# A change to a kernel

A Trainium2 kernel in raw Bass. Each change is traced through the code before it is run; then its result is given, and at the end why.

## The inputs

From the reference program:

~~~python
D_MODEL = 1024
BATCH = 1
SEQ = 256
DEPTH = 1
CHUNK = 64
M_HEADS = 4
M_HEAD_DIM = D_MODEL // M_HEADS
M_WIDTH = M_HEADS * M_HEAD_DIM
CONV_K = 4
SGU_BLOCK = 128
SGU_GROUPS = 4
SGU_WIDTH = D_MODEL
SGU_GROUP_DIM = SGU_WIDTH // SGU_GROUPS
D_FF = 2816
PROJ_SIZES = (M_WIDTH, M_WIDTH, M_WIDTH, M_WIDTH, M_HEADS, M_HEADS, 2 * SGU_WIDTH, D_MODEL, D_MODEL)
N_PROJ = 4 * M_WIDTH + 2 * M_HEADS + 2 * SGU_WIDTH + 2 * D_MODEL
RMS_EPS = 1e-6
LN_EPS = 1e-5
DEPTH_2 = 2
N_EVEN = (DEPTH_2 + 1) // 2
N_ODD = DEPTH_2 // 2
N_SUB = 3
FFN_RES = 0.5
D_FF_2 = ((8 * D_MODEL // 3 + 127) // 128) * 128
POOL_WINDOWS = (2, 4, 8, 16)
POOL_GROUPS = len(POOL_WINDOWS)
POOL_DIM = D_MODEL // 2
POOL_GROUP_DIM = POOL_DIM // POOL_GROUPS
D_SSM = D_MODEL
SSD_HEADDIM = 64
SSD_HEADS = D_SSM // SSD_HEADDIM
SSD_GROUPS = 2
D_STATE = 128
CONV_DIM = D_SSM + 2 * SSD_GROUPS * D_STATE
SSD_CHUNK = 128
IN_AB = POOL_DIM + D_SSM + CONV_DIM + SSD_HEADS
OUT_AB = POOL_DIM + D_SSM
def setup_inputs(seed=0):
    out = dict(first_inputs(seed))
    for name, value in second_inputs(seed + 1).items():
        if name != "x":
            out[name + "_2"] = value
    return out
def setup_inputs(seed=0):
    import zlib
    import numpy as np
    out = dict(_drawn_inputs(seed))
    spreads = {}
    factors = {'mlstm_conv_b': 8.0,
     'mlstm_b_igate': 8.0,
     'mlstm_head_norm_g': 4.352,
     'sgu_norm_g': 4.095,
     'sgu_norm_b': 8.0,
     'ffn2_norm_g': 3.075,
     'pool_scale_2': 7.122,
     'ssd_conv_b_2': 8.0,
     'ssd_d_2': 8.0,
     'ssd_norm_g_2': 4.354,
     'mla_q_norm_g_2': 8.0,
     'mla_kv_norm_g_2': 8.0}
    for name, (base, spread) in spreads.items():
        noise = np.random.default_rng([zlib.crc32(name.encode()), seed]).standard_normal(out[name].shape)
        drawn = base * np.exp(spread * noise) if base else spread * noise
        out[name] = __import__('jax').numpy.asarray(drawn.astype(out[name].dtype))
    for name, factor in factors.items():
        out[name] = (out[name] * factor).astype(out[name].dtype)
    return out
~~~

## The kernel

This version passes the check below. Parts that the changes do not touch are left out, as marked.

~~~python
import numpy as np
import concourse.bass as bass
from concourse import mybir
from contextlib import ExitStack
P = 128
T = 256
W = T + 2
D = 1024
KD = D // P
DFF = 2816
STEPS = DFF // 256
BLK = 2048
SLOTS = 3
HEADS_M, DH_M = 4, 256
SGU_G = 4
SSD_H, SSD_P = 16, 64
MLA_H, NOPE, ROPE = 16, 64, 32
DQ = NOPE + ROPE
NEG = -1.0e30
RMS_EPS, LN_EPS = 1e-6, 1e-5
FFN_BLOCKS = 3 * STEPS
MIX1_IN, MIX1_OUT = 32, 4
MIX2_IN, MIX2_OUT = 12, 6
MIX3_IN, MIX3_UQ, MIX3_UKV, MIX3_OUT = 4, 8, 2, 4
PHASES = [("ffn", 0, FFN_BLOCKS), ("mix1", 0, MIX1_IN + MIX1_OUT), ("ffn", 1, FFN_BLOCKS), ("final", 0, 0),
          ("ffn", 2, FFN_BLOCKS), ("mix2", 0, MIX2_IN + MIX2_OUT), ("ffn", 3, FFN_BLOCKS),
# ... lines 27 to 33 stand in the diff
          ("b_i", 1), ("b_f", 1), ("head_g", 8), ("sgu_bs", 128), ("mod_b", 144), ("norm_g2", 48),
          ("pool_scale", 4), ("conv_w2", 48), ("conv_b2", 12), ("dt_bias", 1), ("a_log", 1), ("ssd_d", 8),
          ("ssd_g", 8), ("q_g", 6), ("kv_g", 2), ("g_final2", 8), ("c", 8), ("w_if", 512), ("w_dt", 128),
          ("w_krope", 768), ("pool_w", 512), ("sgu_wT", 512)]
CONSTS = [("ident", 128), ("maskT", 128), ("ones", 128), ("rope_perm", 96), ("inv_freq", 1),
          ("pool_fix", 64), ("row_of3", 16)]
def offsets(table):
    at, o = {}, 0
    for name, width in table:
        at[name] = (o, o + width)
        o += width
    return at, o
def build_program(nc, a_x, a_pos, a_stream, a_mod, a_params, a_consts, a_sgu, a_out, phases=PHASES):
    F32, F32R, I32 = mybir.dt.float32, mybir.dt.float32r, mybir.dt.int32
    ALU, ACT, AX = mybir.AluOpType, mybir.ActivationFunctionType, mybir.AxisListType
    ds = bass.ds
    P_AT, P_N = offsets(PARAMS)
    C_AT, C_N = offsets(CONSTS)
    first_block, b0 = [], 0
    for _, _, nb in phases:
        first_block.append(b0)
        b0 += nb
    N_BLOCKS = b0
    N_GROUPS = sum(MOD_GROUPS[i] for kind, i, _ in phases if kind == "ffn")
    with ExitStack() as ctx:
        def sb(name, shape, dt=F32):
            return ctx.enter_context(nc.sbuf_tensor(name, shape, dt))
        sems = {}
        def sem(name):
            if name not in sems:
                sems[name] = ctx.enter_context(nc.semaphore(name))
            return sems[name]
        raw = sb("raw", [P, SLOTS, BLK])
        whi = sb("whi", [P, SLOTS, BLK], F32R)
        wlo = sb("wlo", [P, SLOTS, BLK], F32R)
        mod_raw = sb("mod_raw", [P, 2, BLK])
        mod_acc = sb("mod_acc", [P, D])
        mod_tab = sb("mod_tab", [P, 144])
        fold = sb("fold", [P, 32])
        ident_b = sb("ident_b", [P, P], mybir.dt.bfloat16)
        mask_b = sb("mask_b", [P, P], mybir.dt.bfloat16)
        row_parts = sb("row_parts", [96, T], mybir.dt.bfloat16)
        row_of3 = sb("row_of3", [96, 16], mybir.dt.bfloat16)
        c_act = sb("c_act", [P, KD])
        x = sb("x", [P, KD, T])
        xm_wide = sb("xm", [P, KD, W])
        xm = xm_wide[:, :, 0:T]
        sum_cols = sb("sum_cols", [P, KD, 2])
        gmod = sb("gmod", [P, KD])
        gres = sb("gres", [P, KD])
        xh = sb("xh", [P, KD, T], F32R)
        xl = sb("xl", [P, KD, T], F32R)
        std = sb("std", [P, T])
        rstd = sb("rstd", [P, T])
        params = sb("params", [P, P_N])
        consts = sb("consts", [P, C_N])
        cos96 = sb("cos96", [P, T])
        sin96 = sb("sin96", [P, T])
        perm4 = sb("perm4", [P, P])
        rows = sb("rows", [P, 5, T])
        rstats = sb("rstats", [P, 2, 12])
        cols = sb("cols", [P, 72])
        def region(**tensors):
            with ExitStack() as here:
                return [here.enter_context(nc.sbuf_tensor(name, shape, dt)) for name, (shape, dt) in tensors.items()]
        gate, hid, hid_hi, hid_lo, mod_turned, mod_part = region(
            gate=([P, 2, T], F32), hid=([P, 2, T], F32), hid_hi=([P, 2, 2, T], F32R), hid_lo=([P, 2, 2, T], F32R),
            mod_turned=([P, 32, 32], F32), mod_part=([P, 5, 32], F32))
        bank = [ctx.enter_context(nc.psum_tensor(f"bank{i}", [P, 512], F32)) for i in range(8)]
        ACC = bank[0:4]
        GATE, UP, STAT, MODP = bank[4:8]
        def pair(b):
            return b[:, :].rearrange("p (m t) -> p m t", m=2)
        def prm(name):
            lo, hi = P_AT[name]
            return params[:, lo:hi]
        def cst(name):
            lo, hi = C_AT[name]
            return consts[:, lo:hi]
        ident, ones = cst("ident"), cst("ones")
# ... lines 114 to 123 left out
                act.wait_ge(sem("w_used"), n0 - SLOTS + 1 + per * i)
# ... lines 125 to 137 left out
                return None
            return first_block[n] + 1
        halves_index, n_halves = {}, 0
        for n in range(len(phases)):
            if norm_block(n) is not None:
                halves_index[n] = n_halves
                n_halves += 1
        def act_split_halves(act, n):
            if n >= len(phases) or norm_block(n) is None:
                return
            b = norm_block(n)
            s = slot_of(b)
            act.wait_ge(sem(f"w_loaded{s}"), 16 * use_of(b) + 16)
            if b >= SLOTS:
                act.wait_ge(sem("w_used"), b - SLOTS + 1)
            act.activation(whi[:, s, 0:H], raw[:, s, 0:H], ACT.Copy).then_inc(sem("w_half_ready"), 1)
            act.activation(whi[:, s, H:BLK], raw[:, s, H:BLK], ACT.Copy).then_inc(sem("w_hi_ready"), 1)
        def dve_split_half(dve, n, half):
            if norm_block(n) is None:
                return
            b = norm_block(n)
            s = slot_of(b)
            if half == 0:
                dve.wait_ge(sem("w_half_ready"), halves_index[n] + 1)
                dve.tensor_tensor(wlo[:, s, 0:H], raw[:, s, 0:H], whi[:, s, 0:H].bitcast(F32), ALU.subtract)
                return
            c0, c1 = ((H, 3 * H // 2), (3 * H // 2, BLK))[half - 1]
            dve.wait_ge(sem("w_hi_ready"), b + 1)
            ins = dve.tensor_tensor(wlo[:, s, c0:c1], raw[:, s, c0:c1], whi[:, s, c0:c1].bitcast(F32), ALU.subtract)
            if half == 2:
                ins.then_inc(sem("w_lo_ready"), 1)
        PASSES = ((0, 0), (0, 1), (1, 0))
        def pe_in(pe, n0, out, i=0, per=0, first_pass_waits=None, beside=None):
            s = slot_of(n0)
            pe.wait_ge(sem("w_lo_ready"), n0 + 1 + per * i)
            if first_pass_waits is not None:
                for part in range(2):
                    for k in range(KD):
                        pe.wait_ge(sem(("xn_rounded", "xn_split")[part]), first_pass_waits + k + 1)
                        for m in range(2):
                            c = k * 256 + m * P
                            for w in ((whi, wlo) if part == 0 else (whi,)):
                                last = pe.matmul(out[:, m, :], w[:, s, c:c + P], (xh, xl)[part][:, k, :],
                                                 start=(part == 0 and k == 0 and m == 0 and w is whi),
                                                 stop=(part == 1 and k == KD - 1), skip_group_check=True)
                last.then_inc(sem("w_used"), 1)
                return
            for m in range(2):
                for k in range(KD):
                    for j, (wp, ap) in enumerate(PASSES):
                        last = pe.matmul(out[:, m, :], (whi, wlo)[wp][:, s, k * 256 + m * P:k * 256 + m * P + P],
                                         (xh, xl)[ap][:, k, :], start=(k == 0 and j == 0), stop=(k == KD - 1 and j == 2))
                    if beside is not None and k % 4 == 3 and (m, k) != (1, 7):
                        beside(2 * m + k // 4)
            last.then_inc(sem("w_used"), 1)
            if beside is not None:
                beside(3)
        def pe_apart(pe, out):
            pe.matmul(out, ident_b[:, :], ident_b[:, :], start=True, stop=True, skip_group_check=True)
        def pe_tok(pe, n0, out):
            s = slot_of(n0)
            pe.wait_ge(sem("w_lo_ready"), n0 + 1)
            for tt in range(2):
                for k in range(KD):
                    for j, (wp, ap) in enumerate(PASSES):
                        last = pe.matmul(out[:, tt, :], (xh, xl)[ap][:, k, tt * P:tt * P + P],
                                         (whi, wlo)[wp][:, s, k * 256:k * 256 + 256],
                                         start=(k == 0 and j == 0), stop=(k == KD - 1 and j == 2))
            last.then_inc(sem("w_used"), 1)
        def pe_out(pe, n0, hi, lo, first, last_block, i=0, per=0, acc=ACC, banks_free=None, between=None, beside=None):
            s = slot_of(n0)
            pe.wait_ge(sem("w_lo_ready"), n0 + 1 + per * i)
            for d in range(KD):
                if d == 4 and between is not None:
                    between()
                if d == 4 and banks_free is not None:
                    pe.wait_ge(sem(banks_free[0]), banks_free[1])
                for kt in range(2):
                    for j, (wp, ap) in enumerate(PASSES):
                        c = kt * D + d * P
                        mm = pe.matmul(pair(acc[d // 2])[:, d % 2, :], (whi, wlo)[wp][:, s, c:c + P],
                                       (hi, lo)[ap][:, kt, :], start=(first and d % 2 == 0 and kt == 0 and j == 0),
                                       stop=(last_block and kt == 1 and j == 2), skip_group_check=True)
                if last_block and d + 1 in [hi for _, hi in X_TILES[:-1]]:
                    mm.then_inc(sem("acc_ready"), 1)
                if beside is not None and d in (1, 3, 5):
                    beside(d // 2)
            mm.then_inc(sem("w_used"), 1)
            if beside is not None:
                beside(3)
        def dve_residual(dve, n, r, last, scale=None, gain=None, acc=ACC):
            dve_split_half(dve, next_stage(n), 0)
            for b, (k0, k1) in enumerate(X_TILES):
                if b < X_STEPS - 1:
                    dve.wait_ge(sem("acc_ready"), (X_STEPS - 1) * r + b + 1)
                else:
                    dve.wait_ge(sem("w_used"), last + 1)
                if gain is None:
                    dve.scalar_tensor_tensor(out=x[:, k0:k1, :], in0=pair(acc[k0 // 2])[:, k0 % 2:k0 % 2 + k1 - k0, :],
                                             scalar=scale, in1=x[:, k0:k1, :], op0=ALU.mult, op1=ALU.add)\
                       .then_inc(sem("x_updated"), 1)
                else:
                    for k in range(k0, k1):
                        ins = dve.scalar_tensor_tensor(out=x[:, k, :], in0=pair(acc[k // 2])[:, k % 2, :],
                                                       scalar=gain[:, k:k + 1], in1=x[:, k, :], op0=ALU.mult, op1=ALU.add)
                    ins.then_inc(sem("x_updated"), 1)
                if next_stage(n) in pair_index and b in PAIRS_BEHIND:
                    for p in PAIRS_BEHIND[b]:
                        dve_pair(dve, next_stage(n), p)
        def next_stage(n):
            return n + 2 if phases[n + 1][0] == "final" and n + 2 < len(phases) else n + 1
# ... lines 249 to 255 stand in the diff
        def act_norm(act, n, split=True, shift=None):
            ni = norm_index[n]
            act.activation(std[:, 8:9], cols[:, 64:65], ACT.Sqrt)
            for b, (k0, k1) in enumerate(X_TILES):
                if n == 0:
                    act.wait_ge(sem(f"x_loaded{k0 // 4}"), 16)
                else:
                    act.wait_ge(sem("x_updated"), X_STEPS * (last_stage(n) + 1) - X_STEPS + b + 1)
                act.activation(xm[:, k0:k1, :], x[:, k0:k1, :], ACT.Square, scale=D ** -0.5).then_inc(sem("x_squared"), 1)
            if n == 0:
                act.wait_ge(sem("w_loaded_part"), 16)
                act.activation(whi[:, 0, 0:H], raw[:, 0, 0:H], ACT.Copy).then_inc(sem("w_half_ready"), 1)
            if n == AFTER_FINAL:
                act.wait_ge(sem("final_step"), 2)
                act.activation(std[:, 0:4], std[:, 0:4], ACT.Sqrt).then_inc(sem("std_ready"), 1)
            else:
                act.wait_ge(sem("x_summed"), ni + 1)
                act.activation(std[:, 0:2], STAT[:, T:T + 2], ACT.Sqrt, bias=cols[:, 64:65]).then_inc(sem("std_ready"), 1)
            if n == 0:
                act.wait_ge(sem("w_loaded0"), 16)
                act.activation(whi[:, 0, H:BLK], raw[:, 0, H:BLK], ACT.Copy).then_inc(sem("w_hi_ready"), 1)
            if split:
                for k in range(KD):
                    act.wait_ge(sem("xn_ready"), 8 * split_index[n] + k + 1)
                    if shift is None:
                        ins = act.activation(xh[:, k, :], xm[:, k, :], ACT.Copy)
                    else:
                        ins = act.activation(xh[:, k, :], xm[:, k, :], ACT.Identity, bias=shift[:, k:k + 1])
                    ins.then_inc(sem("xn_rounded"), 1)
        def pe_keep_warm(pe, n, count):
# ... lines 286 to 300 stand in the diff
            pe.wait_ge(sem("sum_cols_ready"), 2)
            for b, (k0, k1) in enumerate(X_TILES):
                pe.wait_ge(sem("x_squared"), X_STEPS * ni + b + 1)
                for k in range(k0, k1):
                    for tt in range(2):
                        c = T + 2 * tt
                        mm = pe.matmul(STAT[:, c:c + 2], xm[:, k, tt * P:tt * P + P], sum_cols[:, k, :],
                                       start=(k == 0 and tt == 0), stop=(k == KD - 1), skip_group_check=True)
            mm.then_inc(sem("x_summed"), 1)
        def pe_norm(pe, n):
            ni = norm_index[n]
            if n == 0:
                pe.wait_ge(sem("eps_ready"), 4)
            else:
                pe.wait_ge(sem("silu_done"), STEPS * sum(kind == "ffn" for kind, _, _ in phases[:n]))
            if n == AFTER_FINAL:
                pe_both_sums(pe, n)
            else:
                pe_sums(pe, n)
            if n == 0:
                pe.wait_ge(sem("consts_loaded"), 32)
                pe.wait_ge(sem("masks_ready"), 3)
            pe_keep_warm(pe, n, 15 if n == AFTER_FINAL else 10)
            pe.wait_ge(sem("rstd_ready"), ni + 1)
            for tt in range(2):
                c = tt + 2 if n == AFTER_FINAL else tt
                mm = pe.matmul(STAT[:, tt * P:tt * P + P], rstd[:, c:c + 1].to_broadcast([P, P]), ident,
                               start=(tt == 0), stop=True, skip_group_check=True)
            mm.then_inc(sem("rstd_spread"), 1)
            if n == AFTER_FINAL:
                for tt in range(2):
                    mm = pe.matmul(MODP[:, tt * P:tt * P + P], rstd[:, tt:tt + 1].to_broadcast([P, P]), ident,
                                   start=(tt == 0), stop=True, skip_group_check=True)
                mm.then_inc(sem("final_step"), 1)
            if phases[n][0] != "final":
                pe_keep_warm(pe, n, 18)
        def dve_norm(dve, n, g, shift=None, split=True):
            ni = norm_index[n]
            dve_split_half(dve, n, 1 if n else 0)
            if n == AFTER_FINAL:
                dve.wait_ge(sem("x_summed"), ni + 1)
                dve.tensor_scalar(std[:, 0:2], STAT[:, T:T + 4:2], RMS_EPS, None, ALU.add).then_inc(sem("final_step"), 1)
                dve.wait_ge(sem("final_step"), 1)
                dve.scalar_tensor_tensor(out=std[:, 2:4], in0=std[:, 0:2], scalar=RMS_EPS, in1=STAT[:, T + 1:T + 4:2],
                                         op0=ALU.mult, op1=ALU.add).then_inc(sem("final_step"), 1)
            c = 4 if n == AFTER_FINAL else 2
            dve.wait_ge(sem("std_ready"), ni + 1)
            dve.reciprocal(rstd[:, 0:c], std[:, 0:c]).then_inc(sem("rstd_ready"), 1)
            if n == 0:
                dve_split_half(dve, n, 1)
            dve_split_half(dve, n, 2)
            dve.wait_ge(sem("rstd_spread"), ni + 1)
            dst = xm if split else x
            for k in range(KD):
                ins = dve.scalar_tensor_tensor(out=dst[:, k, :], in0=x[:, k, :], scalar=g[:, k:k + 1],
                                               in1=STAT[:, 0:T], op0=ALU.mult, op1=ALU.mult)
                if split:
                    ins.then_inc(sem("xn_ready"), 1)
                elif k + 1 in [k1 for _, k1 in X_TILES]:
                    ins.then_inc(sem("x_updated"), 1)
            if not split:
                return
            if phases[n][0] in ("mix2", "mix3"):
                dve.tensor_copy(xm_wide[:, :, T:W], shift.unsqueeze(2).to_broadcast([P, KD, 2])).then_inc(sem("shift_column"), 1)
            for k in range(KD):
                dve.wait_ge(sem("xn_rounded"), 8 * split_index[n] + k + 1)
                if shift is None:
                    ins = dve.tensor_tensor(xl[:, k, :], xm[:, k, :], xh[:, k, :].bitcast(F32), ALU.subtract)
                else:
                    ins = dve.scalar_tensor_tensor(out=xl[:, k, :], in0=xm[:, k, :], scalar=shift[:, k:k + 1],
                                                   in1=xh[:, k, :].bitcast(F32), op0=ALU.add, op1=ALU.subtract)
                ins.then_inc(sem("xn_split"), 1)
            if n in MOD_OF:
                layer, j = MOD_OF[n]
                dve.wait_ge(sem("x_updated"), X_STEPS * (last_stage(n) + 1))
                dve.tensor_scalar(gres[:, :], mod_col(layer, j + 2), 1.0 if j == 3 else 0.5, None,
                                  ALU.mult).then_inc(sem("gres_ready"), 1)
            dve_gain(dve, next_stage(n))
        def dve_final_inside(dve):
            g = prm("g_final")
            dve.wait_ge(sem("final_step"), 3)
            for k in range(KD):
                ins = dve.scalar_tensor_tensor(out=x[:, k, :], in0=x[:, k, :], scalar=g[:, k:k + 1], in1=MODP[:, 0:T],
                                               op0=ALU.mult, op1=ALU.mult)
                if k + 1 in [k1 for _, k1 in X_TILES]:
                    ins.then_inc(sem("x_updated"), 1)
        AFTER_FINAL = 4
        norm_index = {n: n - (n > 3) for n in range(len(phases)) if n != 3}
        pair_index = {n: i for i, n in enumerate(n for n in norm_index if n != AFTER_FINAL)}
        split_index = {}
        for n, (kind, idx, _) in enumerate(phases):
# ... lines 392 to 427 left out
        def pe_ffn(pe, n, f, groups):
# ... lines 429 to 434 left out
            pe_apart(pe, STAT[:, 0:P])
            pe_in(pe, F0 + 1, pair(UP))
            def step(q, i, apart):
# ... lines 438 to 440 left out
                if apart:
                    pe_apart(pe, STAT[:, 0:P])
# ... lines 443 to 446 left out
            def mod_fold():
                pe.wait_ge(sem("mod_summed"), group0[f] + groups)
                pe.wait_ge(sem("fold_ready"), 1)
                if n == AFTER_FINAL:
                    pe.wait_ge(sem("x_updated"), X_STEPS * n)
                for r in range(4):
                    parts = mod_part[:, 0:groups, :].rearrange("p g (j r) -> p r g j", r=4)[:, r]
                    mm = pe.matmul(MODP[32 * r:32 * r + 32, 0:8 * groups].rearrange("p (g j) -> p g j", j=8), fold[:, :], parts,
                                   start=True, stop=True, skip_group_check=True)
# ... lines 456 to 476 left out
                act.wait_ge(sem("w_used"), gate_block + 1 + per * i)
# ... lines 478 to 492 left out
        def dve_ffn(dve, n, f, groups):
# ... lines 494 to 506 left out
                dve.wait_ge(sem("w_used"), up_block + 1 + per * i)
# ... lines 508 to 537 left out
            def turns(lo, hi, with_mod):
                g0 = group0[f]
                with dve.Fori(lo, hi) as i:
# ... lines 541 to 565 left out
        MIX_ACC = (STAT, MODP, GATE, UP)
# ... lines 567 to 574 left out
        def dve_conv(dve, name, src, dst, w, t0, done):
            step = 0
            for s in range(1, 4):
                for m in range(2):
# ... lines 579 to 581 left out
                    elif s > 1:
# ... lines 583 to 595 left out
        def pe_row(pe, out, h, c0, c1, start):
            return pe.matmul(out, row_of3[:, h:h + 1].to_broadcast([96, P]), row_parts[:, c0:c1], start=start, stop=True,
                             skip_group_check=True)
        def pe_mask(pe, out, which):
            lhsT, rhs = (ident_b, mask_b) if which == "maskT" else (mask_b, ident_b)
            return pe.matmul(out, lhsT[:, :], rhs[:, :], start=False, stop=True, skip_group_check=True)
# ... lines 602 to 605 left out
        _, merged_hi, _, merged_lo = region(
# ... lines 607 to 611 left out
        def pe_mix1(pe, n, _):
            F0 = first_block[n]
            pe_norm(pe, n)
            def blk(j, **kw):
                if 2 <= j < 10:
                    pe.wait_ge(sem("m1_conv"), 6 * (j - 1))
                elif j >= 10:
# ... lines 619 to 621 left out
            def gates():
                for k in range(KD):
                    mm = pe.matmul(MODP[0:64, 0:T], prm("w_if")[:, k * 64:k * 64 + 64], xm[:, k, :],
                                   start=(k == 0), stop=(k == KD - 1))
                mm.then_inc(sem("m1_gates"), 1)
            def ccols():
                pe.wait_ge(sem("m1_row"), 13)
                for tt in range(2):
                    mm = pe.matmul(STAT[:, 4 * tt:4 * tt + 4], rows[0:4, 0, tt * P:tt * P + P], ident[0:4, 0:4],
                                   start=True, stop=True)
                mm.then_inc(sem("m1_ccols"), 1)
            def head_a(h):
# ... lines 634 to 637 left out
                for st in range(2):
                    for k in range(2):
                        mm = pe.matmul(ACC[0][:, 256 * st:256 * st + T - P * st], qk[:, 8 + 2 * h + k, st * P:st * P + P],
                                       qk[:, 2 * h + k, st * P:T], start=(st == 0 and k == 0), stop=(k == 1),
                                       skip_group_check=True)
# ... lines 643 to 651 left out
            def head_b(h):
# ... lines 653 to 656 left out
                pe.matmul(ACC[3][:, 0:T], ones, p[:, 0:T], start=True, stop=False, skip_group_check=True)
                pe.matmul(ACC[3][:, P:T], ones, p[:, 256:384], start=False, stop=True, skip_group_check=True)
                pe.matmul(ACC[3][:, T:2 * T], row_pick(4, h), rows[0:4, 3, :], start=False, stop=True,
                          skip_group_check=True).then_inc(sem("m1_den"), 1)
                for e in range(2):
                    c = h * DH_M + e * P
                    pe.matmul(ACC[2][:, e * T:e * T + T], v_tok[:, 0, c:c + P], p[:, 0:T], start=(e == 0), stop=False,
                              skip_group_check=True)
                    mm = pe.matmul(ACC[2][:, e * T + P:e * T + T], v_tok[:, 1, c:c + P], p[:, 256:384], start=False,
                                   stop=True, skip_group_check=True)
                mm.then_inc(sem("m1_num"), 1)
            def means():
                pe.wait_ge(sem("m1_p"), 4)
                pe.wait_ge(sem("m1_e_ready"), 8)
                for h in range(HEADS_M):
                    pe.wait_ge(sem("m1_h_paired"), h + 1)
                    pe.matmul(pair(ACC[h // 2])[:, h % 2, :], ones, xm[:, 4 + h, :], start=True, stop=True)\
                      .then_inc(sem("m1_mean"), 1)
            def variances():
                for h in range(HEADS_M):
                    pe.wait_ge(sem("m1_squares_paired"), h + 1)
                    for tt in range(2):
                        c = 2 * h + tt
                        mm = pe.matmul(ACC[2][:, c:c + 1], xm[:, 2 * h, tt * P:tt * P + P], ones[:, 0:1],
                                       start=(h == 0 and tt == 0), stop=True, skip_group_check=True)
                mm.then_inc(sem("m1_var"), 1)
            def spread():
                pe.wait_ge(sem("m1_inv"), 1)
                for h in range(HEADS_M):
                    for tt in range(2):
                        c = 2 * h + tt
                        mm = pe.matmul(pair(ACC[2 + h // 2])[:, h % 2, tt * P:tt * P + P],
                                       cols[:, 32 + c:33 + c].to_broadcast([P, P]), ident,
                                       start=(h % 2 == 0 and tt == 0), stop=True, skip_group_check=True)
                    if h % 2 == 1:
                        mm.then_inc(sem("m1_spread"), 1)
            def sgu():
# ... lines 694 to 697 left out
                for c in range(KD):
                    for nb in range(2):
                        out = pair(ACC[c // 2])[:, c % 2, nb * P:nb * P + P]
                        pe.matmul(out, sgu_v[:, nb, c * P:c * P + P], prm("sgu_wT")[:, (c // 2) * P:(c // 2) * P + P],
                                  start=True, stop=False, skip_group_check=True)
# ... lines 703 to 729 left out
        def act_mix1(act, n, _):
# ... lines 731 to 748 left out
            def head_a(h):
# ... lines 750 to 754 left out
                for st in range(2):
                    c0, c1 = 256 * st, 256 * st + T - P * st
                    act.activation(e1[:, h % 2, c0:c1], ACC[1][:, c0:c1], ACT.Exp,
                                   bias=cols[:, 4 * st + h:4 * st + h + 1]).then_inc(sem("m1_e_ready"), 1)
# ... lines 759 to 763 left out
            def blk(j):
# ... lines 765 to 768 left out
                    act.wait_ge(sem("w_used"), F0 + j + 1)
# ... lines 770 to 778 left out
                act.wait_ge(sem("w_used"), F0 + j + 1)
# ... lines 780 to 782 left out
                elif j < 16:
                    act.activation(sgu_v[:, :, c:c + 256], bank_j, ACT.Gelu).then_inc(sem("m1_evac"), 1)
                else:
                    if j == 16:
                        for tt in range(2):
                            act.wait_ge(sem("m1_sgu_var"), tt + 1)
                            act.activation(cols[:, 20 + tt:21 + tt], cols[:, 17 + 2 * tt:18 + 2 * tt], ACT.Sqrt,
                                           bias=cols[:, 65:66]).then_inc(sem("m1_sgu_std"), 1)
# ... lines 791 to 793 left out
                    elif j < 24:
                        dst, f = pre[:, j % 2], ACT.Sigmoid
                    elif j < 28:
# ... lines 797 to 806 left out
            def round_merged(b):
                act.wait_ge(sem("m1_merged"), b + 1)
                act.activation(merged_hi[:, 2 * b:2 * b + 2, :], xm[:, 2 * b:2 * b + 2, :], ACT.Copy)\
                   .then_inc(sem("m1_rounded"), 1)
            act_split(act, F0 + 2)
            for j in range(MIX1_IN):
# ... lines 813 to 821 left out
                if j == MEAN_AFTER:
                    for h in range(HEADS_M):
                        act.wait_ge(sem("m1_centred"), h + 1)
                        act.activation(xm[:, 2 * h:2 * h + 2, :], qk[:, 2 * h:2 * h + 2, :], ACT.Square)\
                           .then_inc(sem("m1_squared"), 1)
                if j == VAR_AFTER:
                    act.wait_ge(sem("m1_var"), 1)
                    act.activation(cols[:, 24:32], ACC[2][:, 0:8], ACT.Sqrt, scale=1.0 / DH_M, bias=cols[:, 65:66])\
# ... lines 830 to 836 left out
        def dve_mix1(dve, n, _):
# ... lines 838 to 874 left out
            def sgu_stats():
                for tt in range(2):
# ... lines 877 to 882 left out
                    dve.bn_aggr(cols[:, 16 + 2 * tt:18 + 2 * tt], st).then_inc(sem("m1_sgu_var"), 1)
            def sgu_norm(step):
# ... lines 885 to 887 left out
                if i == 0:
                    dve.wait_ge(sem("m1_sgu_std"), tt + 1)
                    dve.reciprocal(cols[:, 22 + tt:23 + tt], cols[:, 20 + tt:21 + tt]).then_inc(sem("m1_sgu_step"), 1)
                    dve.wait_ge(sem("m1_sgu_step"), 3 * tt + 1)
                    dve.tensor_scalar(v, v, cols[:, 16 + 2 * tt:17 + 2 * tt], cols[:, 22 + tt:23 + tt], ALU.subtract,
                                      ALU.mult).then_inc(sem("m1_sgu_step"), 1)
                elif i == 1:
# ... lines 895 to 900 left out
            def blk(j):
# ... lines 902 to 904 left out
                elif 20 <= j < 24:
# ... lines 906 to 909 left out
                elif j >= 28:
# ... lines 911 to 927 left out
            def merge(b):
# ... lines 929 to 932 left out
                dve.tensor_tensor(xm[:, k:k + 2, :], pair(ACC[b]), gsu[:, k:k + 2, :], ALU.mult).then_inc(sem("m1_sum"), 1)
                dve.wait_ge(sem("m1_sum"), b + 1)
                dve.tensor_tensor(xm[:, k:k + 2, :], xm[:, k:k + 2, :], qk[:, k:k + 2, :], ALU.add)\
                   .then_inc(sem("m1_merged"), 1)
            def merged_rest(b):
                dve.wait_ge(sem("m1_rounded"), b + 1)
                dve.tensor_tensor(merged_lo[:, 2 * b:2 * b + 2, :], xm[:, 2 * b:2 * b + 2, :],
                                  merged_hi[:, 2 * b:2 * b + 2, :].bitcast(F32), ALU.subtract).then_inc(sem("m1_split"), 1)
            dve_split(dve, F0 + 2)
            for j in range(MIX1_IN):
# ... lines 943 to 950 left out
                if j == CCOLS_AFTER:
                    dve.wait_ge(sem("m1_ccols"), 1)
                    dve.tensor_copy(cols[:, 0:8], STAT[:, 0:8]).then_inc(sem("m1_cols"), 1)
# ... lines 954 to 959 left out
                if j == MEAN_AFTER - 1:
                    for h in range(HEADS_M):
                        dve.wait_ge(sem("m1_h"), h + 1)
                        dve.tensor_tensor(xm[:, 4 + h, :], qk[:, 2 * h, :], qk[:, 2 * h + 1, :], ALU.add)\
# ... lines 964 to 973 left out
                if j == VAR_AFTER - 1:
                    for h in range(HEADS_M):
                        dve.wait_ge(sem("m1_squared"), h + 1)
                        dve.tensor_tensor(xm[:, 2 * h, :], xm[:, 2 * h, :], xm[:, 2 * h + 1, :], ALU.add)\
                           .then_inc(sem("m1_squares_paired"), 1)
                if j == VAR_AFTER:
                    dve.wait_ge(sem("m1_std"), 1)
                    dve.reciprocal(cols[:, 32:40], cols[:, 24:32]).then_inc(sem("m1_inv"), 1)
# ... lines 982 to 998 left out
        POOLED = (MODP, STAT)
# ... lines 1000 to 1003 left out
        def pe_mix2(pe, n, _):
            F0 = first_block[n]
            pe_norm(pe, n)
            def blk(j, **kw):
                if 2 <= j < 8:
                    pe.wait_ge(sem("m2_conv"), 6 * (j - 1))
                elif j >= 8:
# ... lines 1011 to 1036 left out
            def columns():
                pe.wait_ge(sem("m2_row"), 9)
                for r in range(2):
                    for tt in range(2):
                        mm = pe.matmul(STAT[:, 32 * r + 16 * tt:32 * r + 16 * tt + 16],
# ... lines 1042 to 1050 left out
            def cb_products():
                pe.wait_ge(sem("m2_silu"), 6)
                for g in range(2):
                    pe.wait_ge(sem("m2_x_tok"), g + 1)
                    pe.matmul(ACC[g][:, 0:T], xbc[:, 8 + g, 0:P], xbc[:, 10 + g, :], start=True, stop=True,
                              skip_group_check=True)
                    pe.matmul(ACC[g][:, 256:384], xbc[:, 8 + g, P:T], xbc[:, 10 + g, P:T], start=False, stop=True,
                              skip_group_check=True).then_inc(sem("m2_cb"), 1)
            def pool():
                pe.wait_ge(sem("m2_cols"), 2)
                pe.wait_ge(sem("m2_pool_d"), 1)
                for g in range(4):
                    mm = pe.matmul(pair(POOLED[g // 2])[:, g % 2, :], prm("pool_w")[:, g * P:g * P + P], xm[:, g, :],
# ... lines 1064 to 1077 left out
            def pair_of_heads(k):
# ... lines 1079 to 1084 left out
                for tt, (c0, c1) in enumerate(((0, 256), (256, 384))):
                    for half in range(2):
                        h, r0 = 2 * k + half, 64 * half
                        mm = pe.matmul(out[r0:r0 + 64, tt * P:T], x_tok[:, tt, h * 64:h * 64 + 64], p2[:, h % 4, c0:c1],
                                       start=(tt == 0), stop=(tt == 1), skip_group_check=True)
# ... lines 1090 to 1102 left out
            for b in range(MIX2_OUT):
                if b < 2:
# ... lines 1105 to 1107 left out
                    hi, lo = cat_hi[:, 2 * b:2 * b + 2, :], cat_lo[:, 2 * b:2 * b + 2, :]
                else:
                    pe.wait_ge(sem("m2_split"), b - 1)
                    hi, lo = xh[:, 2 * b - 4:2 * b - 2, :], xl[:, 2 * b - 4:2 * b - 2, :]
                pe_out(pe, F0 + MIX2_IN + b, hi, lo, b == 0, b == MIX2_OUT - 1, acc=MIX_ACC, beside=beside(MIX2_IN + b))
# ... lines 1113 to 1116 left out
        def act_mix2(act, n, _):
# ... lines 1118 to 1120 left out
            def row_chain():
                act.wait_ge(sem("m2_dt"), 1)
                act.activation(cols[0:16, 67:68], MODP[0:16, T:T + 1], ACT.Identity, bias=prm("dt_bias")[0:16, :])\
                   .then_inc(sem("shift_column"), 1)
                act.wait_ge(sem("shift_column"), 2)
                act.activation(r[0:16, 0, :], MODP[0:16, 0:T], ACT.Identity, bias=cols[0:16, 67:68])\
# ... lines 1127 to 1137 left out
                    act.wait_ge(sem("w_used"), F0 + j + 1)
# ... lines 1139 to 1147 left out
                act.wait_ge(sem("w_used"), F0 + j + 1)
# ... lines 1149 to 1151 left out
            def head(h):
# ... lines 1153 to 1157 left out
                for st in range(2):
                    c0, c1 = 256 * st, 256 * st + T - P * st
                    a = NEG_A + 16 * st + h
                    act.activation(e2[:, h % 2, c0:c1], ACC[h % 2][:, c0:c1], ACT.Exp, bias=cols[:, a:a + 1])\
# ... lines 1162 to 1186 left out
            def squares(b):
                act.wait_ge(sem("m2_gated"), b + 1)
                act.activation(zs[:, 2 * b:2 * b + 2, :], xm[:, 2 * b:2 * b + 2, :], ACT.Square)\
                   .then_inc(sem("m2_squared"), 1)
            def root(g):
                act.wait_ge(sem("m2_var"), g + 1)
                act.activation(e2[:, g, 0:T], ACC[g][:, 0:T], ACT.Sqrt, scale=1.0 / 512, bias=cols[:, 64:65])\
                   .then_inc(sem("m2_std"), 1)
            def round_heads(b):
                act.wait_ge(sem("m2_normed"), b + 1)
                act.activation(xh[:, 2 * b:2 * b + 2, :], xm[:, 2 * b:2 * b + 2, :], ACT.Copy).then_inc(sem("m2_rounded"), 1)
# ... lines 1198 to 1221 left out
        def dve_pooling(dve, g0):
# ... lines 1223 to 1226 left out
            for lv in range(g0 + 2):
                sh = 1 << lv
                lo = max(g0, lv)
                src = pu if lv == 0 else xm[:, 4 * (lv % 2):4 * (lv % 2) + 4, :]
                dst = xm[:, 4 * ((lv + 1) % 2):4 * ((lv + 1) % 2) + 4, :]
# ... lines 1232 to 1238 left out
            for g in (g0, g0 + 1):
                s = xm[:, 4 * ((g + 1) % 2) + g, :]
                dve.tensor_tensor(s[:, 0:16], s[:, 0:16], fix[:, g, :], ALU.mult).then_inc(done, 1)
            dve.wait_ge(done, step + 2)
            for g in (g0, g0 + 1):
                s = xm[:, 4 * ((g + 1) % 2) + g, :]
                ins = dve.scalar_tensor_tensor(out=xm[:, g, :], in0=s, scalar=1.0 / (2 << g), in1=pu[:, g, :],
                                               op0=ALU.mult, op1=ALU.subtract)
                ins.then_inc(sem("m2_pool_d") if g == 3 else done, 1)
        def dve_mix2(dve, n, _):
# ... lines 1249 to 1262 left out
            def head(h):
# ... lines 1264 to 1268 left out
                for st in range(2):
# ... lines 1270 to 1272 left out
                    dve.scalar_tensor_tensor(out=p2[:, h % 4, c0:c1], in0=e2[:, h % 2, c0:c1], scalar=cols[:, d:d + 1],
# ... lines 1274 to 1278 left out
            for j in range(MIX2_IN):
# ... lines 1280 to 1301 left out
                if j == 8:
                    dve.wait_ge(sem("m2_columns"), 1)
                    dve.tensor_scalar(cols[:, NEG_A:NEG_A + 32], STAT[:, 0:32], -1.0, None, ALU.mult)\
                       .then_inc(sem("m2_cols"), 1)
                    dve.tensor_copy(cols[:, DT_C:DT_C + 32], STAT[:, 32:64]).then_inc(sem("m2_cols"), 1)
# ... lines 1307 to 1313 left out
            def gate(b):
# ... lines 1315 to 1320 left out
                y = m2_y[:, 2 * b:2 * b + 2, :] if b < 2 else xm[:, 2 * b:2 * b + 2, :]
                dve.tensor_tensor(xm[:, 2 * b:2 * b + 2, :], y, zs[:, 2 * b:2 * b + 2, :], ALU.mult)\
                   .then_inc(sem("m2_gated"), 1)
            def rest(b):
                dve.wait_ge(sem("m2_rounded"), b + 1)
                dve.tensor_tensor(xl[:, 2 * b:2 * b + 2, :], xm[:, 2 * b:2 * b + 2, :],
                                  xh[:, 2 * b:2 * b + 2, :].bitcast(F32), ALU.subtract).then_inc(sem("m2_split"), 1)
            def normalise(g):
# ... lines 1329 to 1331 left out
                for k in range(4 * g, 4 * g + 4):
                    ins = dve.scalar_tensor_tensor(out=xm[:, k, :], in0=xm[:, k, :], scalar=prm("ssd_g")[:, k:k + 1],
# ... lines 1334 to 1357 left out
        def y_pair(dve, k):
# ... lines 1359 to 1363 left out
            y = m2_y if k < 4 else xm
# ... lines 1365 to 1374 left out
        (_, pos_i, pos_f, turns_t, ang) = region(tab_gap=([P, 16, T], F32), tab_pos=([P, T], I32),
# ... lines 1376 to 1379 left out
        V_BANKS = (GATE, UP, MODP, STAT)
# ... lines 1381 to 1390 left out
        MIX3_AT = [kind for kind, _, _ in phases].index("mix3")
# ... lines 1392 to 1394 left out
            act.wait_ge(sem("w_used"), b - SLOTS + 1)
# ... lines 1396 to 1404 left out
        Q_BANKS = (GATE, UP, STAT)
# ... lines 1406 to 1412 left out
        def dve_tables(dve):
# ... lines 1414 to 1420 left out
            for q in range(0, P, ROPE):
                dve.tensor_copy(perm4[q:q + ROPE, q:q + ROPE], cst("rope_perm")[NOPE:DQ, NOPE:DQ]).then_inc(sem("rope_pos"), 1)
                dve.tensor_copy(cols[q:q + ROPE, 69:70], cst("inv_freq")[NOPE:DQ, :]).then_inc(sem("rope_pos"), 1)
# ... lines 1424 to 1426 left out
            dve.tensor_scalar(pos_f[:, :], pos_f[:, :], cols[:, 69:70], None, ALU.mult).then_inc(sem("rope_pos"), 1)
# ... lines 1428 to 1448 left out
        def pe_mix3(pe, n, _):
# ... lines 1450 to 1461 left out
            def latent_sums(g, ks):
                for i, k in enumerate(ks):
                    if k % 2 == 0:
                        pe.wait_ge(sem("m3_squared"), 1 if g == 0 else 2 + k // 2)
                    mm = pe.matmul(STAT[:, g * T:g * T + T], ones, m3_squares[:, k, :], start=(i == 0),
                                   stop=(i == len(ks) - 1), skip_group_check=True)
# ... lines 1468 to 1482 left out
                mm.then_inc(sem("w_used"), 1)
# ... lines 1484 to 1502 left out
                mm.then_inc(sem("w_used"), 1)
            def q_tile(i, part):
# ... lines 1505 to 1508 left out
                if part == 0:
                    if i < 3:
                        pe.wait_ge(sem("w_lo_ready"), b + 1 + (i > 0))
                    elif r == 0:
# ... lines 1513 to 1516 left out
                    elif i < 3:
# ... lines 1518 to 1536 left out
            def scores(h):
# ... lines 1538 to 1548 left out
                pe.matmul(b[:, 0:P], q[:, 0:P], k[:, 0:P], start=True, stop=True, skip_group_check=True)
                pe.matmul(b[:, P:384], q[:, P:T], k[:, :], start=False, stop=True, skip_group_check=True)
# ... lines 1551 to 1559 left out
            def sums(k):
# ... lines 1561 to 1563 left out
                for tt, (c0, c1) in enumerate(((0, 256), (256, 384))):
                    for half in range(2):
                        h, r0 = 2 * k + half, 64 * half
                        mm = pe.matmul(ACC[3][r0:r0 + 64, tt * P:T], v3[:, tt, h * 64:h * 64 + 64], pt3[:, h % 3, c0:c1],
                                       start=(tt == 0), stop=(tt == 1), skip_group_check=True)
# ... lines 1569 to 1604 left out
        def act_mix3(act, n, _):
# ... lines 1606 to 1608 left out
            def round_latent(b):
                act.wait_ge(sem("m3_normed"), 1 if b == 3 else b + 2)
                dst = kv_hi if b == 3 else xh[:, 2 * b:2 * b + 2, :]
                act.activation(dst, xm[:, 2 * b:2 * b + 2, :], ACT.Copy).then_inc(sem("m3_rounded"), 1)
            def root(g):
                act.wait_ge(sem("m3_var"), g + 1)
                act.activation(e3[:, g, 0:T], STAT[:, g * T:g * T + T], ACT.Sqrt, scale=1.0 / (256, 768)[g],
                               bias=cols[:, 64:65]).then_inc(sem("m3_std"), 1)
            for j in range(MIX3_IN):
# ... lines 1618 to 1622 left out
                act.wait_ge(sem("w_used"), F0 + j + 1)
                if j == 0:
                    act.wait_ge(sem("m3_krope"), 1)
                act.activation(xm[:, k:k + 2, :], pair((GATE, UP)[j % 2]), ACT.Copy).then_inc(sem("m3_evac"), 1)
                act.wait_ge(sem("m3_evac"), j + 1)
                act.activation(m3_squares[:, k:k + 2, :], xm[:, k:k + 2, :], ACT.Square).then_inc(sem("m3_squared"), 1)
                if j == 0:
                    act.activation(cols[0:DQ, 67:68], MODP[0:DQ, T:T + 1], ACT.Copy).then_inc(sem("shift_column"), 1)
                    act.wait_ge(sem("shift_column"), 4)
                    act.activation(qs[0:DQ, 1, :], MODP[0:DQ, 0:T], ACT.Identity, bias=cols[0:DQ, 67:68]).then_inc(sem("m3_ks"), 1)
# ... lines 1633 to 1641 left out
            act.wait_ge(sem("w_used"), F0 + UKV0 + 1)
# ... lines 1643 to 1674 left out
                    act.wait_ge(sem("w_used"), F0 + UQ0 + 2 * g + max(r, 1))
# ... lines 1676 to 1719 left out
        def dve_mix3(dve, n, _):
            F0 = first_block[n]
            dve_phase_norm(dve, n)
            def rest(b):
                i = 0 if b == 3 else b + 1
                dve.wait_ge(sem("m3_rounded"), i + 1)
                hi, lo = (kv_hi, kv_lo) if b == 3 else (xh[:, 2 * b:2 * b + 2, :], xl[:, 2 * b:2 * b + 2, :])
                dve.tensor_tensor(lo, xm[:, 2 * b:2 * b + 2, :], hi.bitcast(F32), ALU.subtract).then_inc(sem("m3_split"), 1)
            def scale_latent(g):
# ... lines 1729 to 1734 left out
                for k in range(k0, k1):
                    ins = dve.scalar_tensor_tensor(out=xm[:, k, :], in0=xm[:, k, :], scalar=gain[:, k - k0:k - k0 + 1],
# ... lines 1737 to 1764 left out
            dve.wait_ge(sem("w_used"), F0 + UKV0 + 2)
# ... lines 1766 to 1820 left out
        PE = {"ffn": lambda pe, n, f: pe_ffn(pe, n, f, MOD_GROUPS[f]), "final": lambda pe, n, f: n in norm_index and pe_norm(pe, n),
              "mix1": pe_mix1, "mix2": pe_mix2, "mix3": pe_mix3}
        ACTS = {"ffn": lambda e, n, f: act_ffn(e, n, f, MOD_GROUPS[f]),
                "final": lambda e, n, f: n in norm_index and act_norm(e, n, split=False),
                "mix1": act_mix1, "mix2": act_mix2, "mix3": act_mix3}
        DVE = {"ffn": lambda e, n, f: dve_ffn(e, n, f, MOD_GROUPS[f]), "final": lambda e, n, f: n in norm_index and dve_phase_norm(e, n),
# ... lines 1827 to 1829 left out
        def _(sp):
# ... lines 1831 to 1851 left out
            for b, (k0, k1) in enumerate(X_TILES):
                sp.wait_ge(sem("x_updated"), X_STEPS * (len(phases) - 1) + b + 1)
                sp.dma_start(a_out[:, k0:k1, :], x[:, k0:k1, :]).then_inc(sem("stored"), 16)
            sp.wait_ge(sem("stored"), 16 * X_STEPS)
        @block.gpsimd
        def _(pool):
# ... lines 1858 to 1860 left out
            if N_GROUPS:
# ... lines 1862 to 1864 left out
                def turns(lo, hi):
                    with pool.Fori(lo, hi) as turn:
# ... lines 1867 to 1869 left out
                before = 2 * sum(MOD_GROUPS[f] for kind, f, _ in phases[:5] if kind == "ffn")
# ... lines 1871 to 1876 left out
            if any(kind == "mix3" for kind, _, _ in phases):
                pool_mix3(pool)
        @block.tensor
        def _(pe):
            pe.wait_ge(sem("eps_ready"), 1)
            for _ in range(70):
                pe.matmul(GATE[:, 0:P], row_parts[:, 0:P], row_parts[:, 0:P], start=True, stop=True)
            for n, (kind, f, _) in enumerate(phases):
# ... lines 1885 to 1888 left out
        def _(act):
            act.wait_ge(sem("eps_ready"), 3)
            for n, (kind, f, _) in enumerate(phases):
                ACTS[kind](act, n, f)
        @block.vector
        def _(dve):
            dve.memset(row_parts[:, :], 0.0).then_inc(sem("eps_ready"), 1)
            dve.memset(cols[:, 64:65], RMS_EPS).then_inc(sem("eps_ready"), 1)
            dve.memset(cols[:, 65:66], LN_EPS).then_inc(sem("eps_ready"), 1)
            dve.memset(cols[:, 68:69], 1.0).then_inc(sem("eps_ready"), 1)
            for p in range(N_PAIRS):
# ... lines 1900 to 1906 left out
            for n, (kind, f, _) in enumerate(phases):
# ... lines 1908 to 2016 left out
~~~

## The check

Each version is built for the chip and then run in the instruction-level simulator with its race detector on. The run must end, and the outputs must be finite and agree with the reference within bounds. A version can fail by a data race, a semaphore race, a deadlock, NaN or inf, wrong values, a read of memory that it has not written, or a refusal by the build. The simulator fills memory that was never written with NaN and refuses most reads of bytes that still belong to an earlier tile. The race detector takes semaphore waits and drains, with what follows from them, as order. Queue order serves between TensorE's matmuls and transposes, except in the row-tile case below; on another engine it does not order a compute instruction's write after an earlier compute instruction's read, whatever the distance. It also counts as data races, when nothing orders them, two engines on one PSUM bank and 32-partition quadrant, reads included; two matmuls from different row tiles of one tiling mode into one bank and quadrant; and two Pool instructions in which different Q7 cores both read or both write the same 16 partitions, the cores being counted from each operand's start partition. A wait on an engine's compute instruction covers its earlier compute instructions. Most reads of SBUF or PSUM bytes last written under another tensor's name are refused, padding included.

## Change 1, to the kernel above

~~~diff
--- before.py
+++ after.py
@@ -27,7 +27,7 @@
           ("ffn", 4, FFN_BLOCKS), ("mix3", 0, MIX3_IN + MIX3_UQ + MIX3_UKV + MIX3_OUT), ("ffn", 5, FFN_BLOCKS),
           ("final", 1, 0)]
 TABLES_AT = 2
-X_TILES = ((0, 2), (2, 4), (4, 6), (6, 8))
+X_TILES = ((0, 2), (2, 4), (4, 6), (6, 7), (7, 8))
 X_STEPS = len(X_TILES)
 MOD_GROUPS = {0: 5, 1: 5, 2: 5, 3: 3, 4: 0, 5: 0}
 PARAMS = [("g_ffn1", 8), ("g_mix", 8), ("g_ffn2", 8), ("g_final", 8), ("conv_w1", 64), ("conv_b1", 16),
@@ -249,7 +249,7 @@
         def last_stage(n):
             return n - 2 if phases[n - 1][0] == "final" else n - 1
         N_PAIRS = sum(k1 - k0 == 2 for k0, k1 in X_TILES)
-        PAIRS_BEHIND = {1: (0,), 2: (1,), 3: (2, 3)}
+        PAIRS_BEHIND = {1: (0,), 2: (1,), 4: (2,)}
         def dve_pair(dve, n, p):
             dve.wait_ge(sem("x_squared"), X_STEPS * norm_index[n] + p + 1)
             dve.tensor_tensor(xm[:, 2 * p, :], xm[:, 2 * p, :], xm[:, 2 * p + 1, :], ALU.add).then_inc(sem("x_paired"), 1)
@@ -286,15 +286,18 @@
             bank_ = GATE if n == 0 or phases[n - 1][0] in ("ffn", "final") else ACC[0]
             for _ in range(count):
                 pe.matmul(bank_[:, 0:P], ident_b[:, :], ident_b[:, :], start=True, stop=True, skip_group_check=True)
-        WARM_AHEAD = {1: 8, 3: 2}
+        WARM_AHEAD = {2: 4, 6: 4}
         def pe_sums(pe, n):
-            for t in range(N_PAIRS):
+            for t in (0, 2, 6, 4, 7):
                 if t in WARM_AHEAD and n > 0:
                     pe_keep_warm(pe, n, WARM_AHEAD[t])
-                pe.wait_ge(sem("x_paired"), N_PAIRS * pair_index[n] + t + 1)
+                if t < 6:
+                    pe.wait_ge(sem("x_paired"), N_PAIRS * pair_index[n] + t // 2 + 1)
+                else:
+                    pe.wait_ge(sem("x_squared"), X_STEPS * norm_index[n] + t - 2)
                 for tt in range(2):
-                    mm = pe.matmul(STAT[:, T + tt:T + tt + 1], xm[:, 2 * t, tt * P:tt * P + P], cols[:, 68:69],
-                                   start=(t == 0 and tt == 0), stop=(t == N_PAIRS - 1), skip_group_check=True)
+                    mm = pe.matmul(STAT[:, T + tt:T + tt + 1], xm[:, t, tt * P:tt * P + P], cols[:, 68:69],
+                                   start=(t == 0 and tt == 0), stop=(t == 7), skip_group_check=True)
             mm.then_inc(sem("x_summed"), 1)
         def pe_both_sums(pe, n):
             ni = norm_index[n]
~~~

### Trace

1. The diff, in its order.
- `X_TILES`: the last tile (6, 8) becomes (6, 7) and (7, 8). `X_STEPS` goes from 4 to 5. This touches every loop over tiles and semaphores `acc_ready`, `x_updated`, `x_squared`, `stored`, `x_loaded*`, as well as the accumulator bank reads in `dve_residual`.
- `PAIRS_BEHIND`: becomes {1: (0,), 2: (1,), 4: (2,)}. `N_PAIRS`, which counts tiles of width 2, goes from 4 to 3. This touches `xm` and `x_paired`.
- `WARM_AHEAD` is rekeyed to 2 and 6 with counts of 4 and 4. It touches the bank that `pe_keep_warm` writes.
- `pe_sums` runs over t in (0, 2, 6, 4, 7), reads `xm[:, t]`, waits on `x_paired` or `x_squared`, and writes STAT columns T and T+1.

2. `x_updated` counts. Each stage's `dve_residual` increments once per tile, so 5 times, in both the `gain is None` branch and the gain branch. The non-split norm and `dve_final_inside` increment where `k + 1 in [k1 for _, k1 in X_TILES]`, that is k = 1, 3, 5, 6, 7: also 5. `act_norm` waits for `X_STEPS * (last_stage(n) + 1) - X_STEPS + b + 1`. For n = 1, last_stage = 0, which gives 1..5. The store waits for `X_STEPS * (len(phases) - 1) + b + 1` and ends on `16 * X_STEPS`, 80 for five DMAs. For n = 0, `x_loaded{k0 // 4}` with k0 = 7 gives `x_loaded1`, as for k0 = 6. The printed counts agree.

3. `x_squared` and `x_paired`. `act_norm` increments `x_squared` five times per norm. `dve_pair` waits for `X_STEPS * norm_index[n] + p + 1` for p = 0, 1, 2, and tile p is exactly columns 2p and 2p+1. It increments `x_paired` three times per paired norm. `PAIRS_BEHIND` issues p = 0, 1, 2 after tiles 1, 2, 4, so the total of 3 matches `N_PAIRS`; the n = 0 loop `for p in range(N_PAIRS)` follows. No cycle arises: pair 2 needs square 3, which needs `x_updated` of tile 2, and DVE issued that update before it reached tile 4.

4. `pe_sums` by hand for ni = 0. t = 0 waits `x_paired` 1. t = 2 waits 2. t = 6 waits `x_squared` 6 - 2 = 4, which is tile (6, 7). t = 4 waits `x_paired` 3. t = 7 waits `x_squared` 5, which is tile (7, 8). Columns 0, 2 and 4 hold pair sums; 6 and 7 hold single squares. All eight squares enter once. start falls on t = 0, tt = 0 only. Column T+1 then finds its bit clear and overwrites, as the Trainium skill's PSUM page describes for a group without `first_mm`. t = 7 is issued last and carries stop. The sum is right.

5. `pe_both_sums` for n = 4 uses `X_STEPS * ni + b + 1` with b = 0..4 and covers k = 0..7. start is at k = 0, stop at k = 7. `norm_index` and `AFTER_FINAL` are unaffected. Closed.

6. `acc_ready` counts. `pe_out` increments where `last_block and d + 1 in [hi for _, hi in X_TILES[:-1]]`: the list is 2, 4, 6, 7, so at d = 1, 3, 5, 6. That is four per stage. `dve_residual` waits `(X_STEPS - 1) * r + b + 1` for b < 4: 4r+1 to 4r+4. The counts match, so there is no deadlock here. For b = 4 the wait is `w_used` at last + 1.

7. Are the bank reads behind these waits safe? Column d goes to `pair(acc[d // 2])[:, d % 2, :]`: d = 0, 1 to acc[0], 2, 3 to acc[1], 4, 5 to acc[2], and 6, 7 to acc[3]. Tiles 0, 1 and 2 are released at d = 1, 3, 5, each after its whole bank is written, so DVE reads acc[0] while PE writes acc[1] or later. Different banks, no conflict.

8. Tile 3, (6, 7). It is released by the last matmul of d = 6, at `acc_ready` 4r+4. DVE then reads `pair(acc[3])[:, 0:1, :]` (k0 = 6: bank index 3, offset 0, width 1), or `pair(acc[k // 2])[:, k % 2, :]` with k = 6 in the gain branch. After d = 6, PE goes straight on to d = 7: six matmuls into `pair(acc[3])[:, 1, :]`, the other 256 columns of the same 2 KiB bank, on all 128 partitions. `between` and `banks_free` act only at d = 4, and the in-loop `beside` only at d in (1, 3, 5), so PE waits on nothing between d = 6 and d = 7.

9. Does another wait put the DVE read after d = 7? The only wait that covers d = 7 is on `w_used` at last + 1, incremented on `mm` after the loop; DVE takes it only for b = 4, after the b = 3 read. The leading `dve_split_half(dve, next_stage(n), 0)` waits on `w_half_ready`, which ACT raises after `w_used` at b - SLOTS + 1 = b - 2. The printed return gives b = first_block + 1, hence `w_used` of first_block - 1 for a directly following stage. The last block of the present stage is first_block - 1, and its completion means `w_used` = first_block. So even that wait covers only the block before. Pair waits at b = 1 and 2 go through ACT to earlier tiles of x and do not reach d = 7.

10. Disjoint columns do not help. The Trainium skill's PSUM page states that a TensorE write and a VectorE read in one bank × quadrant collide, disjoint columns included, and the check counts it. Formerly tile (6, 8) waited on `w_used`, after d = 7. The conflict holds for ACC and for MIX_ACC alike, since both map d = 6, 7 onto one bank.

11. Remaining places. The x bytes: ACT squares column 6 while DVE writes column 7, disjoint SBUF bytes. `WARM_AHEAD` writes GATE or ACC[0] as before: columns 0:P of banks. On a mix-following stage ACC[0] is not in MIX_ACC, which mix1, mix2 and mix3 all use for the residual. The warm-up operands and dtypes are unchanged. Some `dve_residual` calls stand in omitted lines, but both functions are printed.

12. Forecast: counts and arithmetic close. The read of acc[3] for tile (6, 7) is unordered with the d = 7 matmuls into that bank, on every schedule, and is met at the first residual. A data race by PSUM bank conflict is expected.

Verdict before the run: it fails with a data race (chance of passing: 4 in 100).

### Result

The version failed with a data race.

~~~text
PsumBankConflict: PSUM bank conflict (core 0): DVE READ(bank3) and the earlier PE WRITE(bank3) both use PSUM bank 3, partitions 0-31, and nothing orders them: the earlier instruction is PE instruction #1703 and engine DVE is only synchronized with PE instructions through #1697.
Prior Instruction I-1104 :  PE Matmult out=[dt.float32@bank3_set+256:[[512, 128], [1, 256]]] in=[dt.float32r@hid_hi_set+256:[[1024, 128], [1, 256]], dt.float32r@wlo_set+6016:[[6144, 128], [1, 128]]] start_tensor_calc=False stop_tensor_calc=True tile_size=(128, 128) tile_position=(0, 0)  update:S[w_used]++1
Current Instruction I-11348 : DVE TensorScalarPtr wait:S[acc_ready]>=4 out=[dt.float32@x_set+1536:[[2048, 128], [1, 256]]] in=[dt.float32@bank3_set:[[512, 128], [1, 256]], 0.5, dt.float32@x_set+1536:[[2048, 128], [1, 256]]] op0=AluOpType.mult reverse0=False op1=AluOpType.add reverse1=False apply_transpose=False is_tensor_scalar_addr=False is_scalar_tensor_tensor=True is_tensor_tensor_scan=False negate_second_output=False  update:S[x_updated]++1
~~~

## Trying a fix

Steps 8 and 9 found this: DVE I-11348, released by `acc_ready`>=4, reads bank3 columns 0-255 unordered with PE #1703, the last d = 7 matmul, six past #1697. Tile (6, 7) must wait on `w_used`; `acc_ready` may keep four counts per stage.

~~~diff
--- before.py
+++ after.py
@@ -229,5 +229,5 @@
             dve_split_half(dve, next_stage(n), 0)
             for b, (k0, k1) in enumerate(X_TILES):
-                if b < X_STEPS - 1:
+                if b < X_STEPS - 2:
                     dve.wait_ge(sem("acc_ready"), (X_STEPS - 1) * r + b + 1)
                 else:
~~~

Both tiles of acc[3] now wait until `w_used` reaches last + 1, which the final d = 7 matmul raises, so no PE write to that bank remains. `acc_ready` still rises four times per stage, in PE order, and the waits 4r+1 to 4r+3 keep their meaning; the fourth increment goes unwaited. The split of squares and sums stays. The remaining risk is a tile count fixed in a left-out line, or a fault hidden behind this one. Chance of passing: 88 in 100.

The patched version passed the check.

The pass confirms that holding tile (6, 7) for `w_used` orders its read; the patched version was not run on a chip. It is a cure: the read really moves behind d = 7. It gives up starting that residual beside those matmuls, but keeps the split. "the fourth increment goes unwaited" holds within a stage only: the next stage's 4(r + 1) + 1 counts it.

## Why change 1 failed

The deciding rule, from the Trainium skill's PSUM page and the check, goes by bank × quadrant, different columns included. Before the change tile (6, 8) took both columns of its bank behind `w_used`.

A chip would be harmed when the two overlap: the page measured `PSUM_COLLISION` and mostly wrong reads for such pairs. This kernel was not run on one.

The trace in hindsight. Step 8 decided it, with step 9 showing that no other wait covers d = 7 and step 10 giving the rule. The printed scalar 0.5 shows that the branch reached was `gain is None`, which step 8 left open beside the gain branch. The failing run reached the first residual, so the n = 0 waits of steps 3 and 4 had been met; it does not show the later counts of steps 2 to 6. The patched version keeps those lines, apart from the tile-3 wait of step 6, so its pass supports them in the simulator. The callers of `dve_residual` rest on left-out lines, as step 11 says. The trace named no second fault, and the run of the patched version showed none.

To carry over. When a tile of accumulator columns is split so that part of a PSUM bank is released early, check every access of another engine to that bank in the same 32-partition quadrants, whatever its columns: each must be ordered before the read or after it.
